# A change to a kernel

A Trainium2 kernel in Tile. Each change is traced through the code before it is run; then its result is given, and at the end why.

## The inputs

From the reference program:

~~~python
D_MODEL = 1024
BATCH = 1
SEQ = 512
DEPTH = 2
DEC_BATCH = 8
DEC_SEQ = 4
PAST_LEN = 4096
PAGE_SIZE = 128
N_AB = (DEPTH + 1) // 2
N_SSD = DEPTH // 2
ML_HEADS = 4
ML_DK = D_MODEL // 16
ML_DV = D_MODEL // 8
ML_QK = ML_HEADS * ML_DK
ML_V = ML_HEADS * ML_DV
GLA_HEADS = 4
GLA_DK = D_MODEL // 16
GLA_DV = D_MODEL // 8
GLA_QK = GLA_HEADS * GLA_DK
GLA_V = GLA_HEADS * GLA_DV
GLA_RANK = 16
GLA_TAU = 16.0
MIX_WIDTH = ML_V + GLA_V
AB_SPLITS = (ML_QK, ML_QK, ML_V, ML_V, ML_HEADS, ML_HEADS,
             GLA_QK, GLA_QK, GLA_V, GLA_V, GLA_RANK)
AB_IN = 2 * ML_QK + 2 * ML_V + 2 * ML_HEADS + 2 * GLA_QK + 2 * GLA_V + GLA_RANK
SSD_INNER = 2 * D_MODEL
SSD_HEADDIM = 64
SSD_HEADS = SSD_INNER // SSD_HEADDIM
SSD_STATE = 128
SSD_GROUPS = 4
SSD_HPG = SSD_HEADS // SSD_GROUPS
SSD_CONV = 4
SSD_CONV_DIM = SSD_INNER + 2 * SSD_GROUPS * SSD_STATE
SSD_IN = SSD_INNER + SSD_CONV_DIM + SSD_HEADS
D_FF = 4 * D_MODEL
CHUNK = 64
DN_ALPHA = (2 * DEPTH) ** 0.25
~~~

The reference program's inputs, by name, type and shape:

~~~text
x_prompt: float32 [1, 512, 1024]
x_sample: float32 [8, 4, 1024]
state_mlstm_C: float32 [1, 8, 4, 64, 128]
state_mlstm_n: float32 [1, 8, 4, 64]
state_mlstm_m: float32 [1, 8, 4]
state_gla_S: float32 [1, 8, 4, 64, 128]
state_ssd_h: float32 [1, 8, 32, 64, 128]
state_ssd_conv: float32 [1, 8, 3, 3072]
ab_w_in: float32 [1, 1024, 3096]
ab_ig_bias: float32 [1, 4]
ab_fg_bias: float32 [1, 4]
ab_ml_norm: float32 [1, 512]
ab_gla_wa2: float32 [1, 16, 256]
ab_gla_ba: float32 [1, 256]
ab_gla_norm: float32 [1, 512]
ab_w_out: float32 [1, 1024, 1024]
ssd_w_in: float32 [1, 1024, 5152]
ssd_conv_w: float32 [1, 4, 3072]
ssd_conv_b: float32 [1, 3072]
ssd_dt_bias: float32 [1, 32]
ssd_a_log: float32 [1, 32]
ssd_d: float32 [1, 32]
ssd_norm: float32 [1, 2048]
ssd_w_out: float32 [1, 2048, 1024]
mlp_w1: float32 [2, 1024, 4096]
mlp_w2: float32 [2, 4096, 1024]
ln_mix_g: float32 [2, 1024]
ln_mix_b: float32 [2, 1024]
ln_mlp_g: float32 [2, 1024]
ln_mlp_b: float32 [2, 1024]
~~~

## The kernel

This version passes the check below. Parts that the changes do not touch are left out, as marked.

~~~python
from contextlib import ExitStack, nullcontext
import numpy as np
import concourse.bass as bass
import concourse.tile as tile
from concourse import mybir
from concourse._compat import with_exitstack
F32 = mybir.dt.float32
F32R = mybir.dt.float32r
U32 = mybir.dt.uint32
AF = mybir.ActivationFunctionType
ALU = mybir.AluOpType
AX = mybir.AxisListType
PSUM = bass.MemoryType.PSUM
P = 128
D = 1024
KT = 8
NP = 512
NB, LS = 8, 4
NS = NB * LS
T = NP + NS
TH = T // 2
PB = NP - TH
HALVES = ((0, TH), (TH, T))
ALPHA = 4.0 ** 0.25
EPS = 1e-5
BIG = 1e38
# ... lines 27 to 32 stand in the diff
    i = np.arange(P)
    c["ident"] = np.eye(P)
# ... lines 35 to 49 left out
    c["smask"] = (s // LS == t // LS) & (s <= t)
# ... lines 51 to 53 left out
    c["seqm"] = (i % 32)[:, None] // LS == np.arange(NB)[None]
    r = np.ones(T); r[NP::LS] = 0
    c["rmask"] = np.broadcast_to(r, (P, T))
# ... lines 57 to 60 left out
    off, cols = {}, []
# ... lines 62 to 69 left out
def _sconsts():
# ... lines 71 to 75 left out
    off, cols, n = {}, [], 0
# ... lines 77 to 82 left out
class WeightStream:
    def __init__(self, tc, raw, hl, bufs):
        self.tc, self.nc, self.raw, self.hl, self.bufs = tc, tc.nc, raw, hl, bufs
        self.blocks, self.tiles, self.done, self.used = [], [], 0, 0
# ... lines 87 to 102 left out
            w = self.raw.tile([P, kt, P], F32, tag="wraw", name="wraw")
            nc.sync.dma_start(out=w, in_=src)
            hi = pool.tile([P, kt, P], F32R, tag="whi", name="whi")
# ... lines 106 to 112 left out
    def next(self):
        look = self.bufs + (self.extra_bufs if self.extra_phase is not None else 0)
        while self.done < len(self.blocks) and len(self.tiles) < self.used + look:
            self._emit()
        t = self.tiles[self.used]
        self.tiles[self.used] = None
        self.used += 1
        return t
@with_exitstack
def trunk_kernel(ctx, tc, a, stages=("ab", "mlp0", "ssd", "mlp1")):
    nc = tc.nc
    V, S, G, TE = nc.vector, nc.scalar, nc.gpsimd, nc.tensor
    cst = ctx.enter_context(tc.tile_pool(name="cst", bufs=1))
    raw = ctx.enter_context(tc.tile_pool(name="raw", bufs=3))
    hl = ctx.enter_context(tc.tile_pool(name="hl", bufs=HLB))
    psd = ctx.enter_context(tc.tile_pool(name="psd", bufs=3, space=PSUM))
    psm = ctx.enter_context(tc.tile_pool(name="psm", bufs=5, space=PSUM))
    def pm(name):
        return psm.tile([P, 512], F32, tag="m", name=name)
# ... lines 132 to 153 left out
    xh = [cst.tile([P, KT, TH], F32R, name=f"xh{h}") for h in range(2)]
    xl = [cst.tile([P, KT, TH], F32R, name=f"xl{h}") for h in range(2)]
    ones = cst.tile([P, P], F32, name="ones")
    V.memset(ones, 1.0)
# ... lines 158 to 160 left out
    def split(hi, lo, src):
        S.copy(hi, src)
        V.tensor_tensor(lo, src, hi.bitcast(F32), ALU.subtract)
    def take_x(pool, bufs=12):
        for h in range(2):
            ws.ahead(h + 1)
            with tc.high_priority():
                for k in range(0, KT, 2):
                    t = pool.tile([P, 2, TH], F32, tag="ft", name="xin", bufs=bufs)
                    nc.sync.dma_start(out=t, in_=a["xT"][h, :, k:k + 2])
                    split(xh[h][:, k:k + 2], xl[h][:, k:k + 2], t)
        ws.ahead(3)
        nc.sync.dma_start(out=lnp, in_=a["lnp"])
    def new_xf(pool, src):
        for h in range(2):
# ... lines 176 to 192 stand in the diff
            ps = pm("psd") if wide[0] and turn[0] % 2 else psd.tile([P, 512], F32, tag="d", name="psd")
        n = kt * 3
        i = 0
        hi, lo = w
# ... lines 197 to 207 stand in the diff
            with tc.high_priority():
                evac(hf, ps[:, :TH])
    def xrhs(k, hf):
        return xh[hf][:, k, :], xl[hf][:, k, :]
    def phase(ntile, rhs, kt, evac, head=0, tail=0, after=None):
        def group(ms):
            wt = [ws.next() for _ in ms]
            for hf in range(2):
                for m, w in zip(ms, wt):
                    dense(w, rhs, kt, hf, lambda h, p, m=m: evac(m, h, p))
                if after is not None and ms[-1] == ntile - 1:
                    after(hf)
        if head:
            group(list(range(head)))
        for m in range(head, ntile - tail):
            group([m])
        if tail:
            group(list(range(ntile - tail, ntile)))
    def residual(first, ln=None):
        def ev(m, hf, ps):
            x = xf[hf][:, m]
            if first:
                V.scalar_tensor_tensor(x, x, ALPHA, ps, ALU.mult, ALU.add)
            else:
                V.tensor_tensor(x, x, ps, ALU.add)
            if ln is not None:
                if m == 1:
                    sums[hf] = ln.tile([P, TH], F32, tag="lns", name="lns", bufs=2)
                    G.tensor_tensor(sums[hf], xf[hf][:, 0], x, ALU.add)
                elif 1 < m < KT - 1:
                    G.tensor_tensor(sums[hf], sums[hf], x, ALU.add)
        return ev
    sums = [None, None]
    def layernorm(hf, i, pool, out=None):
# ... lines 242 to 261 left out
        S.activation(rs, rs, AF.Exp, scale=-0.5)
        for k in range(KT):
            xk, gk, bk = x[:, k], g[:, k:k + 1], b[:, k:k + 1]
# ... lines 265 to 275 left out
    def mlp(l, pool, xp, out):
        for c in range(4):
            hid = {}
            def ev1(m, hf, ps):
# ... lines 280 to 282 left out
                c0, c1 = HALVES[hf]
# ... lines 284 to 287 left out
            def hrhs(k, hf):
                c0, c1 = HALVES[hf]
# ... lines 290 to 296 left out
    def ab(pool):
# ... lines 298 to 309 left out
        selt = pool.tile([P, 4, P], F32, tag="sc", name="selt", bufs=4)
        nc.sync.dma_start(out=selt, in_=a["sel"])
        S.copy(selr, selt)
# ... lines 313 to 319 left out
        n0 = pool.tile([P, 2, NB], F32, name="n0", bufs=1)
        nc.sync.dma_start(out=n0, in_=a["n0"])
# ... lines 322 to 325 left out
        def sc(name, shape=(P, NP)):
            return pool.tile(list(shape), F32, tag="sc", name=name, bufs=4)
        def small(name, shape, tag=None, bufs=1):
            return pool.tile(list(shape), F32, tag=tag or name, name=name, bufs=bufs)
        def rows_bc(r):
            S.copy(rb[0:4], r)
            V.tensor_tensor(rb[32:36], r, rb[0:4].bitcast(F32), ALU.subtract)
        def row_bc(h):
            p = pm("rowbc")
            for j in range(2):
# ... lines 336 to 341 stand in the diff
        def tokmajor(key, h):
            x = fm[key + "v", h]
            if h == 0:
# ... lines 345 to 368 stand in the diff
            x = fm[key][:, c0:c1]
            n1 = min(c1, NP)
            if kind in ("gq", "mk"):
                S.mul(x, ps, 0.125)
            elif kind in ("mo", "gg"):
                S.activation(x, ps, AF.Abs)
                S.activation(x, x, AF.Exp, scale=-1.0)
                S.activation(x, x, AF.Ln, bias=1.0)
                V.scalar_tensor_tensor(x, ps, 0.0, x, ALU.min, ALU.subtract)
# ... lines 378 to 393 stand in the diff
            st = small("bst", [P, 4, 6], bufs=2)
            mv = small("bmv", [P, 4, 2], bufs=2)
            for i in range(4):
                for j in range(i + 1):
                    TE.matmul(num[i], sT[:, i] if j == i else sT[:, (4, 7, 9)[j] + i - j - 1], vt[key][:, j, h, :w],
                              start=j == 0, stop=j == i)
                V.bn_stats(st[:, i], num[i][:, :128])
                V.bn_aggr(mv[:, i], st[:, i])
            mean, var = mv[:, :, 0], mv[:, :, 1]
            f = small("hf", [P, 4], bufs=2)
            nb = small("hb", [P, 4], bufs=2)
            if enm is None:
                S.activation(f, var, AF.Ln, bias=epsc)
                S.activation(f, f, AF.Exp, scale=-0.5)
            else:
                r = small("hr", [P, 4], bufs=2)
                for k in range(2):
                    d = pp[k][:, :260].rearrange("p (i c) -> p i c", i=2)[:, :, 128]
                    V.tensor_tensor(r[:, 2 * k:2 * k + 2], d, enm[:, 2 * k:2 * k + 2], ALU.max)
                    V.scalar_tensor_tensor(r[:, 2 * k:2 * k + 2], d, -1.0, r[:, 2 * k:2 * k + 2], ALU.mult, ALU.max)
                V.reciprocal(r, r)
                V.tensor_tensor(f, r, r, ALU.mult)
                V.tensor_tensor(f, f, var, ALU.mult)
                S.activation(f, f, AF.Ln, bias=epsc)
                S.activation(f, f, AF.Exp, scale=-0.5)
                V.tensor_tensor(f, f, r, ALU.mult)
            V.scalar_tensor_tensor(nb, mean, -1.0, f, ALU.mult, ALU.mult)
# ... lines 421 to 437 stand in the diff
            for q in range(2):
                p = pm("fst")
                for b in range(4):
                    TE.matmul(p[:, :260], kdt[q][:, b], vt[key][:, b, 2 * q:2 * q + 2].rearrange("p e c -> p (e c)"),
                              start=b == 0, stop=b == 3)
                st = pool.tile([P, 130], F32, tag="pst", name="pst", bufs=2)
                for e in range(2):
                    r = slice(64 * e, 64 * e + 64)
                    S.copy(st[r], p[r, 130 * e:130 * e + 130])
                nc.sync.dma_start(out=outs[:, q], in_=st[:, :128])
                if key == "m":
                    nc.sync.dma_start(out=a["p_n"][:, q:q + 1], in_=st[:, 128:129])
        def sample(key, q_, ksT, kstk, w, wl0, cols, den):
            st_in, st_out = a["C0" if key == "m" else "S0"], a["s_C" if key == "m" else "s_S"]
            vs = vraw[key]
            pbd = small("pbd", [P, 4, NS])
            V.tensor_tensor(pbd, ksT[:, None, :].broadcast_to([P, 4, NS]), hmask[:, :, None].broadcast_to([P, 4, NS]), ALU.mult)
            qz = small("qz", [P, 2, 2, NS])
            for q in range(2):
                qw = small("qw", [P, NS])
# ... lines 458 to 473 stand in the diff
                    nb = b1 - b0
# ... lines 475 to 480 stand in the diff
                    V.tensor_tensor(c0[q][:, b0:b1], c0[q][:, b0:b1], uv[:, :, :128], ALU.add)
                    if key == "m":
                        V.tensor_copy(nn[:, b0:b1], uv[:, :, 128])
                if key == "m":
                    nw = small("nw", [P, NB])
                    V.tensor_tensor(nw, n0[:, q], wl0[:, q], ALU.mult)
# ... lines 487 to 514 stand in the diff
                S.activation(f, f, AF.Ln, bias=epsc, scale=1.0 / 128)
                S.activation(f, f, AF.Exp, scale=-0.5)
                V.tensor_tensor(f, f, r, ALU.mult)
            else:
                S.activation(f, var[:, :P], AF.Ln, bias=epsc, scale=1.0 / 128)
                S.activation(f, f, AF.Exp, scale=-0.5)
# ... lines 521 to 527 stand in the diff
            for q in range(2):
                A = ft("A")
                t = ft("lat")
                for hf in range(2):
                    c0, c1 = HALVES[hf]
                    p = pm("la")
                    TE.matmul(p[:, :TH], wa2[:, q * P:(q + 1) * P], gate[:, c0:c1], start=True, stop=True)
                    S.activation(t[:, c0:c1], p[:, :TH], AF.Abs, bias=ba[:, q:q + 1])
                    V.tensor_scalar(A[:, c0:c1], p[:, :TH], ba[:, q:q + 1], 0.0, ALU.add, ALU.min)
                S.activation(t, t, AF.Exp, scale=-1.0)
                S.activation(t, t, AF.Ln, bias=1.0)
# ... lines 539 to 544 stand in the diff
            sst = small("sst", [P, NS], bufs=1)
            gla["sst"] = sst
            A, Q, K = gla["A"], [fm["gq", i] for i in range(2)], [fm["gk", i] for i in range(2)]
            zk = []
            for j in range(2):
                z = pool.tile([P, NP], F32, name=f"zk{j}", bufs=1)
                G.memset(z, 0.0)
                zk.append(z)
            skz = [pool.tile([P, 2, 4, NS], F32, name=f"skz{j}", bufs=1) for j in range(2)]
            for j in range(2):
                G.memset(skz[j], 0.0)
            n = 0
            for q in range(2):
                sT = gla["sT"][q] = pool.tile([P, 2, 10, P], F32, tag="sT", name="sT", bufs=2)
# ... lines 559 to 564 stand in the diff
                        TE.matmul(p[:, b * P:(b + 1) * P], K[q][:, b * P:(b + 1) * P], qm[:, e, b * P:(b + 1) * P],
                                  start=True, stop=True)
                    V.tensor_tensor(sT[:, e, 0:4], p.rearrange("p (b c) -> p b c", b=4),
                                    ident[:, None, :].broadcast_to([P, 4, P]), ALU.mult)
                for L in LEVELS[::-1] + (128, 256):
# ... lines 570 to 573 left out
                    F = sc("F")
                    Fv = F.rearrange("p (n u l) -> p n u l", u=2, l=L)
                    V.tensor_tensor(F.rearrange("p (n c) -> p n c", n=nb), A[q][:, :NP].rearrange("p (n c) -> p n c", n=nb),
                                    Av[:, :, 0, L - 1:L].broadcast_to([P, nb, 2 * L]), ALU.subtract)
# ... lines 578 to 581 left out
                    for e in range(2):
                        V.tensor_tensor(zq[:, :, e].rearrange("p b (n l) -> p b n l", l=L),
                                        Fv[:, :, 1].rearrange("p (b n) l -> p b n l", b=256 // m),
# ... lines 585 to 590 stand in the diff
                            TE.matmul(p[:, 2 * m * b:2 * m * (b + 1)], z[:, 2 * m * b:2 * m * b + P],
                                      zq[:, b].rearrange("p e t -> p (e t)"), start=True, stop=True)
                        pv = p.rearrange("p (b e t) -> p e b t", e=2, t=m)
                        if L < 64:
                            mask = C(f"lv{L}", "p (n l) -> p n l", l=L)[:, None].broadcast_to([P, 4, nb // 4, L])
                            for e in range(2):
                                V.copy_predicated(sT[:, e, 0:4].rearrange("p b (n u l) -> p b n u l", u=2, l=L)[:, :, :, 1],
                                                  mask.bitcast(U32), pv[:, e].rearrange("p b (n l) -> p b n l", l=L))
                        elif L == 64:
                            S.copy(sT[0:64, :, 0:4, 64:], pv[0:64])
                        else:
                            S.copy(sT[:, :, 4:10:5], pv)
                    else:
                        for i in range(2):
                            p = pm("gs")
                            TE.matmul(p, z[:, i * P:(i + 1) * P], zq[:, 0].rearrange("p e t -> p (e t)"), start=True, stop=True)
                            S.copy(sT[:, :, 5 + 2 * i:7 + 2 * i], p.rearrange("p (e b t) -> p e b t", e=2, b=2))
# ... lines 608 to 613 stand in the diff
                kt = pool.tile([P, 4, P], F32, tag="kdt", name="kdt", bufs=2)
                S.copy(kt, p.rearrange("p (b c) -> p b c", b=4))
                gla["kst"].append(kt)
            for L, mk in ((0, "seye"), (1, "sl1"), (2, "sl2")):
                z = skz[L % 2]
                zq = small("szq", [P, 2, NS])
                for q in range(2):
                    As, Qs, Ks = A[q][:, NP:], Q[q][:, NP:], K[q][:, NP:]
                    if L:
                        F = small("sF", [P, NS])
                        Fv = F.rearrange("p (n u l) -> p n u l", u=2, l=L)
                        Asv = As.rearrange("p (n u l) -> p n u l", u=2, l=L)
                        V.tensor_tensor(F.rearrange("p (n c) -> p n c", c=2 * L), As.rearrange("p (n c) -> p n c", c=2 * L),
                                        Asv[:, :, 0, L - 1:L].broadcast_to([P, NS // (2 * L), 2 * L]), ALU.subtract)
# ... lines 628 to 632 left out
                    else:
# ... lines 634 to 639 stand in the diff
                if L:
                    V.copy_predicated(sst, C(mk).bitcast(U32), p[:, :NS])
                else:
                    V.tensor_tensor(sst, p[:, :NS], C(mk), ALU.mult)
        def gla_last(q):
# ... lines 645 to 653 stand in the diff
            kz = small("gkz", [P, 2, 4, NS], bufs=1)
            G.memset(kz, 0.0)
            kstk = small("gkstk", [P, 2, P], bufs=1)
            for q in range(2):
                As = A[q][:, NP:].rearrange("p (b t) -> p b t", t=LS)
                last = As[:, :, LS - 1:LS]
                S.activation(w[:, q], A[q][:, NP:], AF.Exp, scale=1.0 / 16)
                S.activation(wl0[:, q, :, None], last, AF.Exp, scale=1.0 / 16)
                d = small("gdl", [P, NB, LS])
                V.tensor_tensor(d, last.broadcast_to([P, NB, LS]), As, ALU.subtract)
                d = d.rearrange("p b t -> p (b t)")
# ... lines 665 to 674 stand in the diff
            z, t, b = rw[0:4], rw[32:36], rw[64:68]
            V.tensor_copy(z, gate[32:36])
            S.activation(t, z, AF.Abs)
# ... lines 678 to 680 left out
            V.tensor_tensor_scan(out=b, data0=C("rmask")[32:36], data1=t, initial=0.0, op0=ALU.mult, op1=ALU.add)
            uw = pool.tile([P, T], F32, name="uw", bufs=1)
            G.memset(uw, 0.0)
            u = uw[0:4]
            V.tensor_tensor(u, gate[0:4], b, ALU.subtract)
            u1 = z
            V.tensor_copy(u1, u)
            V.tensor_tensor(u1[:, NP::LS], u[:, NP::LS], m0, ALU.max)
            M = t
            V.tensor_scalar(M, C("rmask")[0:4], 1.0, BIG, ALU.subtract, ALU.mult)
            V.tensor_tensor_scan(out=M, data0=M, data1=u1, initial=0.0, op0=ALU.add, op1=ALU.max)
            m = b
            V.tensor_tensor(m, b, M, ALU.add)
            nc.sync.dma_start(out=a["p_m"], in_=m[:, NP - 1:NP])
            ms = small("ms", [4, NB])
            V.tensor_copy(ms, m[:, NP + LS - 1::LS])
            nc.sync.dma_start(out=a["s_m"], in_=ms)
            enm = uw[64:68]
            S.activation(enm, m, AF.Exp, scale=-1.0)
            ml["enm"] = enm
            wl = uw[32:36]
            V.tensor_scalar(wl[:, :NP], u[:, :NP], M[:, NP - 1:NP], None, ALU.subtract)
            Ms = M[:, NP:].rearrange("p (b t) -> p b t", t=LS)
            V.tensor_tensor(wl[:, NP:].rearrange("p (b t) -> p b t", t=LS), u[:, NP:].rearrange("p (b t) -> p b t", t=LS),
                            Ms[:, :, LS - 1:LS].broadcast_to([4, NB, LS]), ALU.subtract)
            S.activation(wl, wl, AF.Exp)
            nM = uw[96:100]
            V.tensor_scalar(nM, M, -1.0, None, ALU.mult)
            nMs = small("nMs", [4, NS])
            wi = small("wi", [4, NB, LS])
            V.tensor_tensor(wi, m0[:, :, None].broadcast_to([4, NB, LS]), Ms, ALU.subtract)
            S.activation(wi, wi, AF.Exp)
            wl0 = pool.tile([4, NB], F32, name="wl0", bufs=1)
# ... lines 714 to 719 stand in the diff
            cols = pool.tile([P, 4, 68], F32, name="cols", bufs=1)
            V.tensor_copy(cols, p.rearrange("p (b c) -> p b c", b=4)[:, :, :68])
            ml["cols"] = cols
            bd = sc("bd")[0:4, :384].rearrange("p (j h t) -> p j h t", j=3, h=4)
            wls = small("wls", [4, NS])
            V.tensor_copy(wls, wl[:, NP:])
            for j, r in enumerate((u[:, NP:], wls, enm[:, NP:])):
                V.tensor_tensor(bd[:, j], r[:, None, :].broadcast_to([4, 4, NS]), i4[0:4, :, None].broadcast_to([4, 4, NS]), ALU.mult)
            p = pm("sc")
            for j in range(2):
                TE.matmul(p[:, 2 * j:2 * j + 2], bd[:, j].rearrange("p h t -> p (h t)"), ones[0:4, 0:2], start=True, stop=True)
            TE.matmul(p[:, 32:64], hstk[0:4], nMs, start=True, stop=True)
            TE.matmul(p[:, 128:256], ones[0:4], bd[:, 2].rearrange("p h t -> p (h t)"), start=True, stop=True)
            for q in range(2):
                TE.matmul(p[:, 64 + 32 * q:96 + 32 * q], hfeat[0:4, q], wi.rearrange("p b t -> p (b t)"), start=True, stop=True)
                TE.matmul(p[:, 4 + 8 * q:12 + 8 * q], hfeat[0:4, q], wl0, start=True, stop=True)
            sv = pool.tile([P, 256], F32, name="sv", bufs=1)
# ... lines 737 to 743 stand in the diff
            if e == 0:
                ml["E"] = pool.tile([P, 2, 10, P], F32, tag="sT", name="E", bufs=2)
            E = ml["E"][:, e]
            for i in range(4):
                u = cols[:, i, h:h + 1]
                V.tensor_scalar(E[:, i], bc[:, i * P:(i + 1) * P], u, 0.0, ALU.add, ALU.min)
                if i < 3:
                    o = (4, 7, 9)[i]
                    S.activation(E[:, o:o + 3 - i].rearrange("p b c -> p (b c)"), bc[:, (i + 1) * P:], AF.Exp, bias=u)
            S.activation(E[:, 0:4], E[:, 0:4], AF.Exp)
            G.affine_select(out=E[:, 0:4], in_=E[:, 0:4], pattern=[[0, 4], [1, P]], compare_op=ALU.is_ge, fill=0.0,
                            base=0, channel_multiplier=-1)
# ... lines 756 to 761 stand in the diff
            V.tensor_tensor(E[:, 0:4], E[:, 0:4], p.rearrange("p (b c) -> p b c", b=4), ALU.mult)
            p = pm("mo1")
            TE.matmul(p[:, :384], kz[:, :P], Q[:, P:NP], start=True, stop=True)
            V.tensor_tensor(E[:, 4:7], E[:, 4:7], p[:, :384].rearrange("p (b c) -> p b c", b=3), ALU.mult)
            p = pm("mo2")
# ... lines 767 to 778 stand in the diff
                kt = pool.tile([P, 4, P], F32, tag="kdt", name="kdt", bufs=2)
# ... lines 780 to 791 stand in the diff
                    V.tensor_scalar(kz[:, q, 2 * q + e], K[q][:, NP:], hm[:, e:e + 1], None, ALU.mult)
                TE.matmul(p[:, :NS], kz[:, q].rearrange("p h t -> p (h t)"), Q[q][:, NP:], start=q == 0, stop=q == 1)
            E = small("sE", [P, NS])
            V.tensor_scalar(E, sv[:, 32:64], sv[:, 0:1], 0.0, ALU.add, ALU.min)
            S.activation(E, E, AF.Exp)
# ... lines 797 to 808 stand in the diff
                dense(w, xrhs, KT, hf, lambda h, p, m=m: evac(m, h, p))
        for m, key in enumerate(order[:-4]):
            if m >= HEAD:
# ... lines 812 to 832 stand in the diff
        con = pool.tile([P, SCONSTS.shape[1]], F32, name="scon", bufs=1)
# ... lines 834 to 840 left out
        for i in range(2):
            t = pool.tile([P, 8, P], F32, name=f"xz{i}", bufs=1)
            G.memset(t, 0.0)
            xz.append(t)
        return con, prm, cv0, xz
    def ssd(pool, ypool, dram, right, ahead, consts):
        conv = ExitStack()
        cpool = conv.enter_context(tc.tile_pool(name="conv", bufs=1, side="right", reuse_waits="tile"))
# ... lines 849 to 860 left out
        rows = pool.tile([P, T], F32, tag="E", name="rows", bufs=2)
        cols = pool.tile([P, 5, 96], F32, name="scols", bufs=1)
        dec = pool.tile([P, 32, 12], F32, name="dec", bufs=1)
# ... lines 864 to 870 left out
                t = pool.tile([P, 4, TQ], F32, tag="fm", name="dtq", bufs=4)
# ... lines 872 to 898 left out
            rm = pool.tile([32, T], F32, tag="fm", name="rm", bufs=4)
# ... lines 900 to 953 left out
        def group(g, Bf, Cf):
# ... lines 955 to 966 left out
            for b in range(5):
                n = P if b < 4 else NS
                tk = slice(b * P, b * P + n)
                E = pool.tile([P, 8, P], F32, tag="E", name="E", bufs=2)
                E = E[:n, :, :n]
# ... lines 972 to 1050 left out
        def ev_z(g, j):
            def ev(hf, ps):
                c0, c1 = HALVES[hf]
# ... lines 1054 to 1096 left out
            Bf = pool.tile([P, T], F32, tag="fm", name="Bf", bufs=4)
            Cf = pool.tile([P, T], F32, tag="fm", name="Cf", bufs=4)
# ... lines 1099 to 1122 left out
        hpool = right.enter_context(tc.tile_pool(name="ssdh", bufs=1, side="right", reuse_waits="tile"))
# ... lines 1124 to 1141 left out
    def ssd_out(Y, yh, sqs, parts, norms, pool, xp, ypool):
# ... lines 1143 to 1145 left out
        yh.append(pool.tile([P, 4, T], F32R, name="yh1", bufs=1))
        parts(1, yh[1], None)
        lows.append(ypool.tile([P, 4, T], F32R, tag="Y", name="yl1", bufs=4))
        parts(1, yh[1], lows[1])
        def add(g):
            res = residual(g == 0)
            def ev(m, hf, ps):
                t = pool.tile([P, TH], F32, tag="ot", name="ot", bufs=2)
                V.tensor_tensor(t, ps, sqs[g, hf], ALU.mult)
                res(m, hf, t)
            return ev
# ... lines 1157 to 1159 left out
        for ms in ([0, 1, 2, 3], [4], [5], [6], [7]):
            wt = [ws.next() for _ in ms]
            for hf in range(2):
                for m, w in zip(ms, wt):
                    for g in range(2):
                        dense(w, rhs, 4, hf, lambda h, p: add(g)(m, h, p), 4 * g)
            if ms[0] == 0:
                norms((2, 3))
                for g in (2, 3):
                    for hf in range(2):
                        for j in range(4):
                            y = Y[g][:, j, slice(*HALVES[hf])]
                            G.tensor_tensor(y, y, sqs[g, hf], ALU.mult)
                    parts(g, lambda j, hf: xh[hf][:, 4 * g - 8 + j], lambda j, hf: xl[hf][:, 4 * g - 8 + j])
        phase(8, xrhs, KT, residual(False, xp), tail=TAIL, after=lambda hf: launch(layernorm(hf, 2, xp)))
# ... lines 1175 to 1177 left out
    while n < len(stages):
        st = stages[n]
        src = spill
        with ExitStack() as stk:
            if st == "ssd":
                right = stk.enter_context(ExitStack())
                ypool = right.enter_context(tc.tile_pool(name="ssdy", bufs=1, side="right", reuse_waits="tile"))
                dram = right.enter_context(tc.tile_pool(name="ssdd", bufs=1, space=bass.MemoryType.DRAM))
                if n == 0:
                    consts = ssd_consts(left.enter_context(tc.tile_pool(name="ssdc", bufs=1, reuse_waits="tile")))
                with tc.tile_pool(name="ssd", bufs=1, reuse_waits="tile") as pool:
                    if n == 0:
                        with tc.tile_pool(name="xin", bufs=1) as p2:
                            take_x(p2, 2)
# ... lines 1192 to 1198 stand in the diff
            xp = stk.enter_context(tc.tile_pool(name=f"x{n}", bufs=1, side="right" if st == "ab" else "left", reuse_waits="tile"))
            new_xf(xp, src)
            order = stk.enter_context(ExitStack())
            order.enter_context(tc.manual_schedule(engines={mybir.EngineType.PE}))
            wide[0] = False
            if st == "ab":
                with tc.tile_pool(name="hlxa", bufs=HLX, reuse_waits="tile") as hlx:
                    ws.lend(hlx, "abo", HLX)
                    phase(8, xrhs, KT, residual(True, xp), tail=TAIL, after=lambda hf: launch(layernorm(hf, 0, xp)))
                n += 1
            elif st == "ssd":
                with tc.tile_pool(name="ssdo", bufs=1, reuse_waits="tile") as pool, \
                        tc.tile_pool(name="hlxs", bufs=2, reuse_waits="tile") as hlx:
# ... lines 1212 to 1215 left out
            if n < len(stages) and stages[n].startswith("mlp"):
                with tc.tile_pool(name=stages[n], bufs=1, reuse_waits="tile") as pool, \
                        tc.tile_pool(name="hlxm" + stages[n], bufs=HLX, reuse_waits="tile") as hlx:
                    ws.lend(hlx, stages[n], HLX)
                    mlp(int(stages[n][3]), pool, xp, a["yT"] if n + 1 == len(stages) else None)
                    if n + 1 < len(stages):
                        ws.lend(None, None, 0)
                        ahead = [(ws.next(), psd.tile([P, 512], F32, tag="d", name="psd") if m < 3 else pm("psd"))
# ... lines 1224 to 1226 left out
                    flush()
# ... lines 1228 to 1244 left out
def layout(i):
# ... lines 1246 to 1253 left out
    sp = dict(mq=(0, 256), mk=(256, 512), mv=(512, 1024), mo=(1024, 1536), mi=(1536, 1540), mf=(1540, 1544),
              gq=(1544, 1800), gk=(1800, 2056), gv=(2056, 2568), gg=(2568, 3080), ga=(3080, 3096))
# ... lines 1256 to 1303 left out
    return dict(y_prompt=y[:NP].reshape(1, NP, D), y_sample=y[NP:].reshape(NB, LS, D),
                p_C=r["p_C"].transpose(1, 0, 2).reshape(1, 1, 4, 64, P), p_n=r["p_n"].T.reshape(1, 1, 4, 64),
                p_m=r["p_m"].reshape(1, 1, 4), p_S=r["p_S"].transpose(1, 0, 2).reshape(1, 1, 4, 64, P),
                s_C=st(r["s_C"]), s_n=r["s_n"].transpose(2, 1, 0).reshape(1, NB, 4, 64),
                s_m=r["s_m"].T.reshape(1, NB, 4), s_S=st(r["s_S"]),
                p_h=r["p_h"].transpose(0, 2, 1).reshape(1, 1, 32, 64, P),
# ... lines 1310 to 1327 left out
~~~

## The check

Each version is built for the chip and then run in the instruction-level simulator with its race detector on. The run must end, and the outputs must be finite and agree with the reference within bounds. A version can fail by a data race, a semaphore race, a deadlock, NaN or inf, wrong values, a read of memory that it has not written, or a refusal by the build. The simulator fills memory that was never written with NaN and refuses most reads of bytes that still belong to an earlier tile. Tile gives a tile its slot at its first write; tiles of one tag take their slots in the order in which the code first writes them, while other ready work may be reordered; a deadlock over slots is found when the kernel is built.

## Change 1, to the kernel above

~~~diff
--- before.py
+++ after.py
@@ -27,6 +27,7 @@
 HLB, HLX = 5, 4
 HEAD, TAIL = 5, 5
 LNW = 8, 24, 50
+W = dict(dec=12, gates=60, sc=12, lev=16, v=8, kd=8, out=20, end=12, c0=20, u=10, s=12, ml=14)
 LEVELS = (64, 32, 16, 8, 4, 2, 1)
 def _consts():
     c = {}
@@ -176,17 +177,25 @@
             xf[h] = pool.tile([P, KT, TH], F32, name=f"xf{h}", bufs=1)
             if src is not None:
                 S.dma_start(out=xf[h], in_=src[h])
-    tasks, last = [], [None]
+    lanes, last = {}, [None]
     turn, wide = [0], [False]
-    def launch(gen):
-        tasks.append([next(gen), gen])
-    def advance():
-        tasks[0][0] = next(tasks[0][1], None)
-        if tasks[0][0] is None:
-            tasks.pop(0)
+    def launch(gen, lane="norm"):
+        lanes.setdefault(lane, []).append([next(gen), gen])
+    def advance(q):
+        q[0][0] = next(q[0][1], None)
+        if q[0][0] is None:
+            q.pop(0)
+    def tick():
+        for q in lanes.values():
+            if q and q[0][0] > 0:
+                q[0][0] -= 1
+            elif q:
+                advance(q)
     def flush():
-        while tasks:
-            advance()
+        while any(lanes.values()):
+            for q in lanes.values():
+                if q:
+                    advance(q)
     def dense(w, rhs, kt, hf, evac, k0=0, ps=None):
         if ps is None:
             turn[0] += 1
@@ -197,11 +206,7 @@
         for k in range(k0, k0 + kt):
             rh, rl = rhs(k, hf)
             for wt, rt in ((hi, rh), (hi, rl), (lo, rh)):
-                if tasks:
-                    if tasks[0][0] == 0:
-                        advance()
-                    else:
-                        tasks[0][0] -= 1
+                tick()
                 last[0] = TE.matmul(ps[:, :TH], wt[:, k, :], rt, start=i == 0, stop=i == n - 1).ins
                 i += 1
         if evac is not None:
@@ -336,6 +341,10 @@
                 TE.matmul(p[:, 256 * j:256 * j + 256], selr[:, h], rb[:, 256 * j:256 * j + 256], start=True, stop=True)
             return p
         gate = ft("gate")
+        ready = set()
+        def need(*keys):
+            while not ready.issuperset(keys):
+                yield 0
         fm = {}
         vt = {}
         vraw = {}
@@ -345,24 +354,29 @@
                 vt[key] = pool.tile([P, 4, 4, 130], F32, tag="vt", name="vt", bufs=2)
                 G.memset(vt[key][:, :, :, 128:], 1.0)
                 vraw[key] = pool.tile([P, 4, NS], F32, tag="vs", name="vs", bufs=1)
+            yield W["v"]
             p = pm("vtr")
             for b in range(4):
                 TE.transpose(p[:, b * P:(b + 1) * P], x[:, b * P:(b + 1) * P], ident)
             S.copy(vt[key][:, :, h, :128], p.rearrange("p (b c) -> p b c", b=4))
             G.tensor_copy(vraw[key][:, h], x[:, NP:])
             if h == 3:
+                yield W["v"]
                 p = pm("vstk")
                 TE.transpose(p[:, :P], vraw[key].rearrange("p h t -> p (h t)"), ident)
                 st = pool.tile([P, 130], F32, tag="vstk", name="vstk", bufs=2)
                 V.memset(st[:, 128:], 1.0)
                 S.copy(st[:, :128], p[:, :P])
                 vraw[key] = st
+                ready.add(key + "vt")
         def evac(m, hf, ps):
             key = order[m]
             c0, c1 = HALVES[hf]
             kind, i = key
             if kind == "gate":
                 S.activation(gate[:, c0:c1], ps, AF.Identity, bias=gbias)
+                if hf == 1:
+                    ready.add(key)
                 return
             if hf == 0:
                 fm[key] = ft(kind)
@@ -378,16 +392,13 @@
                 S.activation(x, x, AF.Exp)
                 if kind == "gg":
                     V.tensor_tensor(x, x, ps, ALU.mult)
-                mx = gla if kind == "gg" else ml
-                cg = mx["cg"][i]
-                G.tensor_tensor(cg[:, c0:n1], cg[:, c0:n1], x[:, :n1 - c0], ALU.mult)
-                if hf == 1:
-                    V.tensor_tensor(mx["y"][:, i], mx["y"][:, i], x[:, PB:], ALU.mult)
             else:
                 S.copy(x, ps)
+            if hf == 1:
+                ready.add(key)
         order = [("gate", 0)] + [(k, i) for k, n in (("gq", 2), ("gk", 2), ("gv", 4), ("mq", 2), ("mk", 2),
                                                      ("mv", 4), ("gg", 4), ("mo", 4)) for i in range(n)]
-        def head_out(key, h, sT, enm=None):
+        def head_out(mx, key, h, sT, enm=None):
             pp = [pm("num"), pm("num")]
             w = 128 if enm is None else 130
             num = [pp[i // 2][:, 130 * (i % 2):130 * (i % 2) + w] for i in range(4)]
@@ -421,17 +432,23 @@
             hn = sc("hn")
             for i in range(4):
                 S.activation(hn[:, i * P:(i + 1) * P], num[i][:, :128], AF.Identity, scale=f[:, i:i + 1], bias=nb[:, i:i + 1])
+            yield
             p = pm("hot")
             for i in range(4):
                 TE.transpose(p[:, i * P:(i + 1) * P], hn[:, i * P:(i + 1) * P], ident)
             cg = ft("cg", NP)
             V.tensor_scalar(cg, p, gn[key][:, h:h + 1], None, ALU.mult)
-            return cg
+            mx["cg"].append(cg)
+            yield
         def finish(mx, kk, hf):
             c0, c1 = HALVES[hf]
             n = min(c1, NP) - c0
             for h in range(4):
-                split(xh[hf][:, kk + h, :n], xl[hf][:, kk + h, :n], mx["cg"][h][:, c0:c0 + n])
+                cg, x = mx["cg"][h][:, c0:c0 + n], fm["gg" if mx is gla else "mo", h][:, c0:c1]
+                G.tensor_tensor(cg, cg, x[:, :n], ALU.mult)
+                split(xh[hf][:, kk + h, :n], xl[hf][:, kk + h, :n], cg)
+                if hf == 1:
+                    V.tensor_tensor(mx["y"][:, h], mx["y"][:, h], x[:, PB:], ALU.mult)
             if hf == 1:
                 split(xh[1][:, kk:kk + 4, PB:], xl[1][:, kk:kk + 4, PB:], mx["y"])
         def final_state(kdt, key, outs):
@@ -458,16 +475,35 @@
                 V.tensor_tensor(qw, q_[q][:, NP:], w[:, q], ALU.mult)
                 for e in range(2):
                     V.tensor_scalar(qz[:, q, e], qw, hm[:, e:e + 1], None, ALU.mult)
+            c0 = []
+            for q in range(2):
+                t = pool.tile([P, NB, 128], F32, tag="z4", name="c0", bufs=2)
+                S.dma_start(out=t, in_=st_in[:, q])
+                c0.append(t)
+            yield W["c0"]
             num = pm("snum")
             nv = num[:, :P].rearrange("p (h t) -> p h t", h=4)
             TE.matmul(num[:, :P], vs[:, :128], pbd.rearrange("p h t -> p (h t)"), start=True, stop=False)
-            c0 = [None, None]
             for q in range(2):
-                c0[q] = pool.tile([P, NB, 128], F32, tag="z4", name="c0", bufs=2)
-                S.dma_start(out=c0[q], in_=st_in[:, q])
                 for b in range(NB):
                     TE.matmul(nv[:, 2 * q:2 * q + 2, LS * b:LS * b + LS], c0[q][:, b], qz[:, q, :, LS * b:LS * b + LS],
                               start=False, stop=q == 1 and b == NB - 1)
+            y = small("sy", [P, P])
+            S.copy(y, num[:, :P])
+            d = None
+            if key == "m":
+                d = pm("sden")
+                TE.matmul(d[:, :P], ones, pbd.rearrange("p h t -> p (h t)"), start=True, stop=False)
+                for q in range(2):
+                    qn = small("qn", [P, 2, NB, LS])
+                    V.tensor_tensor(qn, qz[:, q].rearrange("p e (b t) -> p e b t", b=NB),
+                                    n0[:, q, None, :, None].broadcast_to([P, 2, NB, LS]), ALU.mult)
+                    TE.matmul(d[:, 64 * q:64 * q + 64], ones, qn.rearrange("p e b t -> p (e b t)"), start=False, stop=q == 1)
+                r = small("sr", [P, P])
+                S.activation(r, d[:, :P], AF.Abs)
+                V.tensor_tensor(r, r, den[:, :P], ALU.max)
+                V.reciprocal(r, r)
+            for q in range(2):
                 G.tensor_tensor(c0[q], c0[q], wl0[:, q, :, None].broadcast_to([P, NB, 128]), ALU.mult)
                 nn = small("nn", [P, NB])
                 for b0, b1 in ((0, 3), (3, 6), (6, 8)):
@@ -475,6 +511,7 @@
                     vm = sc("vm", [P, nb, 130])
                     G.tensor_tensor(vm, vs[:, None, :].broadcast_to([P, nb, 130]),
                                     seqm[:, b0:b1, None].broadcast_to([P, nb, 130]), ALU.mult)
+                    yield W["u"]
                     u = pm("supd")
                     TE.matmul(u[:, :130 * nb], kstk[:, q], vm.rearrange("p b c -> p (b c)"), start=True, stop=True)
                     uv = u[:, :130 * nb].rearrange("p (b c) -> p b c", b=nb)
@@ -487,28 +524,17 @@
                     V.tensor_tensor(nn, nn, nw, ALU.add)
                     nc.sync.dma_start(out=a["s_n"][:, q], in_=nn)
                 nc.sync.dma_start(out=st_out[:, q], in_=c0[q])
-            y = small("sy", [P, P])
-            S.copy(y, num[:, :P])
+            yield W["s"]
             mu = pm("smu")
             TE.matmul(mu[:, :P], ones, y, start=True, stop=True)
             V.scalar_tensor_tensor(y, mu[:, :P], -1.0 / 128, y, ALU.mult, ALU.add)
             sq = small("ssq", [P, P])
             S.activation(sq, y, AF.Square)
+            yield W["s"]
             var = pm("svar")
             TE.matmul(var[:, :P], ones, sq, start=True, stop=True)
             f = small("sf", [P, P])
             if key == "m":
-                d = pm("sden")
-                TE.matmul(d[:, :P], ones, pbd.rearrange("p h t -> p (h t)"), start=True, stop=False)
-                for q in range(2):
-                    qn = small("qn", [P, 2, NB, LS])
-                    V.tensor_tensor(qn, qz[:, q].rearrange("p e (b t) -> p e b t", b=NB),
-                                    n0[:, q, None, :, None].broadcast_to([P, 2, NB, LS]), ALU.mult)
-                    TE.matmul(d[:, 64 * q:64 * q + 64], ones, qn.rearrange("p e b t -> p (e b t)"), start=False, stop=q == 1)
-                r = small("sr", [P, P])
-                S.activation(r, d[:, :P], AF.Abs)
-                V.tensor_tensor(r, r, den[:, :P], ALU.max)
-                V.reciprocal(r, r)
                 r2 = small("sr2", [P, P])
                 V.tensor_tensor(r2, r, r, ALU.mult)
                 V.tensor_tensor(f, r2, var[:, :P], ALU.mult)
@@ -521,7 +547,7 @@
             V.tensor_tensor(y, y, f, ALU.mult)
             y4 = y.rearrange("p (h t) -> p h t", h=4)
             V.tensor_tensor(y4, y4, gn[key][:, :, None].broadcast_to([P, 4, NS]), ALU.mult)
-            return y4
+            (gla if key == "g" else ml)["y"] = y4
         gla = {}
         def gla_decay():
             gla["A"] = []
@@ -539,6 +565,7 @@
                 V.tensor_tensor(t, A, t, ALU.subtract)
                 V.tensor_tensor_scan(out=A, data0=C("rmask"), data1=t, initial=0.0, op0=ALU.mult, op1=ALU.add)
                 gla["A"].append(A)
+                yield W["dec"]
         def gla_scores():
             gla["sT"] = {}
             gla["kst"] = []
@@ -559,6 +586,7 @@
                 qm = pool.tile([P, 2, NP], F32, tag="z4", name="qm", bufs=2)
                 for e in range(2):
                     S.activation(qm[:, e], Q[q][:, :NP], AF.Identity, scale=hm[:, e:e + 1])
+                yield W["sc"]
                 for e in range(2):
                     p = pm("gd")
                     for b in range(4):
@@ -585,6 +613,7 @@
                                         qm[:, e].rearrange("p (b n u l) -> p b n u l", b=256 // m, u=2, l=L)[:, :, :, 1], ALU.mult)
                     V.tensor_tensor(z.rearrange("p (n u l) -> p n u l", u=2, l=L)[:, :, 0],
                                     K[q][:, :NP].rearrange("p (n u l) -> p n u l", u=2, l=L)[:, :, 0], Fv[:, :, 0], ALU.mult)
+                    yield W["lev"]
                     if L <= 128:
                         p = pm("gs")
                         for b in range(256 // m):
@@ -608,6 +637,7 @@
                 kd = sc("kd")
                 S.activation(kd, A[q][:, :NP], AF.Exp, bias=gla_last(q), scale=-1.0 / 16)
                 V.tensor_tensor(kd, kd, K[q][:, :NP], ALU.mult)
+                yield W["kd"]
                 p = pm("kdt")
                 for b in range(4):
                     TE.transpose(p[:, b * P:(b + 1) * P], kd[:, b * P:(b + 1) * P], ident)
@@ -634,6 +664,7 @@
                         V.tensor_copy(zq[:, q], Qs)
                         for e in range(2):
                             V.tensor_scalar(z[:, q, 2 * q + e], Ks, hm[:, e:e + 1], None, ALU.mult)
+                yield W["kd"]
                 p = pm("ss")
                 for q in range(2):
                     TE.matmul(p[:, :NS], z[:, q].rearrange("p h t -> p (h t)"), zq[:, q], start=q == 0, stop=q == 1)
@@ -645,9 +676,17 @@
             t = small("alast", [P, 1])
             V.tensor_scalar(t, gla["A"][q][:, NP - 1:NP], 1.0 / 16, None, ALU.mult)
             return t
-        def gla_out():
-            gla["cg"] = [head_out("g", h, gla["sT"][h // 2][:, h % 2]) for h in range(4)]
-            final_state(gla["kst"], "g", a["p_S"])
+        def pipeline(gens, gap):
+            todo, live = list(gens), []
+            while todo or live:
+                if todo:
+                    live.append(todo.pop(0))
+                for g in list(live):
+                    if next(g, "end") == "end":
+                        live.remove(g)
+                    else:
+                        yield gap
+        def gla_samples():
             A, K = gla["A"], [fm["gk", i] for i in range(2)]
             w = small("gw", [P, 2, NS], bufs=1)
             wl0 = small("gwl0", [P, 2, NB], bufs=1)
@@ -665,10 +704,11 @@
                 S.activation(d, d, AF.Exp, scale=1.0 / 16)
                 for e in range(2):
                     V.scalar_tensor_tensor(kz[:, q, 2 * q + e], K[q][:, NP:], hm[:, e:e + 1], d, ALU.mult, ALU.mult)
+                yield W["kd"]
                 p = pm("gkt")
                 TE.transpose(p[:, :P], kz[:, q].rearrange("p h t -> p (h t)"), ident)
                 S.copy(kstk[:, q], p[:, :P])
-            gla["y"] = sample("g", [fm["gq", i] for i in range(2)], gla["sst"], kstk, w, wl0, None, None)
+            yield from sample("g", [fm["gq", i] for i in range(2)], gla["sst"], kstk, w, wl0, None, None)
         ml = {}
         def ml_gates():
             rw = pool.tile([P, T], F32, name="rw", bufs=1)
@@ -714,6 +754,7 @@
             V.tensor_copy(wl0, wi[:, :, LS - 1])
             V.tensor_copy(nMs, nM[:, NP:])
             ml["nM"] = nM
+            yield W["gates"]
             p = pm("uwt")
             for b_ in range(4):
                 TE.transpose(p[:, b_ * P:(b_ + 1) * P], uw[:, b_ * P:(b_ + 1) * P], ident)
@@ -737,7 +778,7 @@
             V.tensor_copy(sv[:, :20], p[:, :20])
             V.tensor_copy(sv[:, 32:256], p[:, 32:256])
             ml["sv"] = sv
-        def ml_scores(h):
+        def ml_head(h):
             q, e = h // 2, h % 2
             cols = ml["cols"]
             bc = row_bc(h)
@@ -756,6 +797,7 @@
             K, Q = fm["mk", q], fm["mq", q]
             kz = sc("kz")
             S.activation(kz, K[:, :NP], AF.Identity, scale=hm[:, e:e + 1])
+            yield W["ml"]
             p = pm("md")
             for i in range(4):
                 TE.matmul(p[:, i * P:(i + 1) * P], kz[:, i * P:(i + 1) * P], Q[:, i * P:(i + 1) * P], start=True, stop=True)
@@ -767,12 +809,12 @@
             TE.matmul(p[:, :256], kz[:, P:2 * P], Q[:, 2 * P:NP], start=True, stop=True)
             TE.matmul(p[:, 256:384], kz[:, 2 * P:3 * P], Q[:, 3 * P:NP], start=True, stop=True)
             V.tensor_tensor(E[:, 7:10], E[:, 7:10], p[:, :384].rearrange("p (b c) -> p b c", b=3), ALU.mult)
-            return E
-        def ml_out():
-            rows_bc(ml["nM"][:, :NP])
-            ml["cg"] = [head_out("m", h, ml_scores(h), ml["cols"][:, :, 64 + h]) for h in range(4)]
+            yield W["ml"]
+            yield from head_out(ml, "m", h, E, ml["cols"][:, :, 64 + h])
+        def ml_last():
             kts = []
             for q in range(2):
+                yield W["kd"]
                 p = pm("mkt")
                 for b in range(4):
                     TE.transpose(p[:, b * P:(b + 1) * P], fm["mk", q][:, b * P:(b + 1) * P], ident)
@@ -780,12 +822,15 @@
                 V.tensor_tensor(kt.rearrange("p b (e c) -> p b e c", e=2), p.rearrange("p (b e c) -> p b e c", b=4, e=2),
                                 ml["cols"][:, :, 32 + 2 * q:34 + 2 * q, None].broadcast_to([P, 4, 2, 64]), ALU.mult)
                 kts.append(kt)
+            yield W["end"]
             final_state(kts, "m", a["p_C"])
+        def ml_samples():
             sv = ml["sv"]
             K, Q = [fm["mk", i] for i in range(2)], [fm["mq", i] for i in range(2)]
             kz = small("gkz", [P, 2, 4, NS], bufs=1)
             G.memset(kz, 0.0)
             kstk = small("gkstk", [P, 2, P], bufs=1)
+            yield W["kd"]
             p = pm("mss")
             for q in range(2):
                 for e in range(2):
@@ -797,12 +842,40 @@
             V.tensor_tensor(E, E, C("smask"), ALU.mult)
             V.tensor_tensor(E, E, p[:, :NS], ALU.mult)
             for q in range(2):
+                yield W["kd"]
                 p = pm("mkt2")
                 TE.transpose(p[:, :P], kz[:, q].rearrange("p h t -> p (h t)"), ident)
                 V.tensor_scalar(kstk[:, q], p[:, :P], sv[:, 2:3], None, ALU.mult)
             w = sv[:, 64:128].rearrange("p (q t) -> p q t", q=2)
             wl0 = sv[:, 4:20].rearrange("p (q b) -> p q b", q=2)
-            ml["y"] = sample("m", Q, E, kstk, w, wl0, None, sv[:, 128:256])
+            yield from sample("m", Q, E, kstk, w, wl0, None, sv[:, 128:256])
+        def gla_lane():
+            gla["cg"] = []
+            yield from need(("gate", 0))
+            yield W["dec"]
+            yield from gla_decay()
+            yield from need(("gq", 1), ("gk", 1))
+            yield from gla_scores()
+            yield from need("gvt")
+            yield from pipeline([head_out(gla, "g", h, gla["sT"][h // 2][:, h % 2]) for h in range(4)], W["out"])
+            yield W["end"]
+            final_state(gla["kst"], "g", a["p_S"])
+            ready.add("gla")
+            yield from gla_samples()
+            yield from need("ml")
+            yield from ml_samples()
+        def ml_lane():
+            ml["cg"] = []
+            yield from need(("gate", 0))
+            yield from ml_gates()
+            yield from need("gla", ("mq", 1), ("mk", 1))
+            rows_bc(ml["nM"][:, :NP])
+            ready.add("mscores")
+            yield from pipeline([ml_head(h) for h in range(4)], W["ml"])
+            yield from ml_last()
+            ready.add("ml")
+        launch(gla_lane(), "gla")
+        launch(ml_lane(), "ml")
         heads = [ws.next() for _ in range(HEAD)]
         for hf in range(2):
             for m, w in enumerate(heads):
@@ -812,21 +885,14 @@
                 w = ws.next()
                 for hf in range(2):
                     dense(w, xrhs, KT, hf, lambda h, p, m=m: evac(m, h, p))
-            if key == ("gate", 0):
-                gla_decay()
-                ml_gates()
-            elif key[0] in ("gv", "mv"):
-                tokmajor(key[0][0], key[1])
-            if key == ("gk", 1):
-                gla_scores()
-            elif key == ("gv", 3):
-                gla_out()
-            elif key == ("mv", 3):
-                ml_out()
+            if key[0] in ("gv", "mv"):
+                launch(tokmajor(key[0][0], key[1]), "v")
         tails = [ws.next() for _ in range(4)]
         for hf in range(2):
             for m, w in enumerate(tails, len(order) - 4):
                 dense(w, xrhs, KT, hf, lambda h, p, m=m: evac(m, h, p))
+            if hf == 0:
+                flush()
             finish(gla, 4, hf)
             finish(ml, 0, hf)
     def ssd_consts(pool):
@@ -1192,7 +1258,8 @@
                     out = ssd(pool, ypool, dram, right, ahead, consts)
                 left.close()
             if st == "ab":
-                with tc.tile_pool(name="ab", bufs=1, reuse_waits="tile") as pool:
+                with tc.tile_pool(name="ab", bufs=1, reuse_waits="tile") as pool, \
+                        tc.manual_schedule(engines={mybir.EngineType.PE}):
                     ab(pool)
                 if "ssd" in stages:
                     consts = ssd_consts(left.enter_context(tc.tile_pool(name="ssdc", bufs=1, reuse_waits="tile")))
~~~

### Trace

1. Hunks in order.
- `W`: trace-time yield weights.
- `lanes`, `tick`, `flush`: several generator queues, each stepped once per dense matmul.
- `dense`: calls `tick()`.
- `ready`, `need`: a Python set of keys.
- `tokmajor`: becomes a generator and sets `gvt` or `mvt`; tags "m", "vt", "vs", "vstk".
- `evac`: sets keys; the gate multiplies on `cg` and `y` leave.
- `head_out`: two yields, appends `cg`.
- `finish`: takes over the gate multiplies and reads `fm["gg"/"mo", h]`.
- `sample`: `c0` loads (tag "z4", bufs 2) move up; `sy`, `sden`, `sr` move ahead of the state update.
- Yields in `gla_decay`, `gla_scores`, `gla_samples`, `ml_gates`, `ml_head`, `ml_last`, `ml_samples`; tags "sc" (4), "sT" (2), "kdt" (2), "m" (5).
- `pipeline`, `gla_lane`, `ml_lane`, launches, `flush()` at `hf == 0`.
- `manual_schedule` for PE around `ab`.

2. Tick count. One dense call has 8×3 = 24 ticks, one full tile 48. `order` is gate 0, gq 1-2, gk 3-4, gv 5-8, mq 9-10, mk 11-12, mv 13-16, gg 17-20, mo 21-24. The heads use ticks 1-240; gate hf 1 is evacuated at 144, gq1 at 192, gk1 at 240. Tile m ≥ 5 ends at 240+48(m−4): gv3 at 432, mq1 528, mk1 624, mv0 672, mv1 720, mv2 768, mv3 816, gg3 1008. Tail hf 0 ends at 1104, then `flush()`. A yield of k costs k+1 ticks.

3. Is `None` ever yielded to `advance`? The bare yields of `head_out` pass through `pipeline`, where `next(g, "end")` returns None and `yield gap` follows. `advance` sees only integers or exhaustion, so no lane is dropped early.

4. GLA lane. `gla_decay` runs at 158, 171, and ends at 184; `need` holds until 241. Per q, `gla_scores` has one yield of 13 ticks, nine levels of 17 (7 in `LEVELS` plus 128, 256) and one of 9: 175. Two q end at 591, and the three sample levels add 27, giving 618. `gvt` was set near 450. The GLA pipeline yields 8 times at 21 ticks: 786. `W["end"]` adds 13, so `final_state` and `ready.add("gla")` fall at about 799.

5. Does `ml_lane` wait for `vt["m"]`? It waits on `need("gla", ("mq", 1), ("mk", 1))`; `mvt` is set but never needed. Timing decides. In the same tick 799 the lane starts. Pipeline steps cost 15 ticks: 799 h0a, 814 h0b, 829 h1a, 844 h0c, 859 h1b, 874 h2a, 889 h1c, 904 h2b, 919 h3a, 934 h0 end and h2c, 949 h3b, 964 h1 end and h3c. Step c is the first segment of `head_out` (the `num` matmuls); the end step follows a fourth step d (`hot`).

6. Step 5 omitted the d steps; recounted by round. Round 1: h0a. Round 2: h0b, h1a. Round 3: h0c, h1b, h2a. Round 4: h0d, h1c, h2b, h3a. Round 5: h0 ends, h1d, h2c, h3b. So h0c is at 844 and h3a at 919, after h0d, h1c, h2b. Head h of `vt["m"]` is written 9 ticks after its tile: 681, 729, 777, 825, and `vraw["m"]` becomes the stack at 834. Every read of `vt["m"][:, j, h]` is traced at 844 or later, behind its write. The missing `need("mvt")` does no harm at these weights.

7. Slots of tag "sT", bufs 2. The two GLA `sT` tiles are last read by `head_out` before 799. `ml["E"]` is allocated at h0a and again at h2a. The first takes a freed slot, and the second takes the other. Each head keeps its own local view `E = ml["E"][:, e]`; h1a runs before h2a replaces the entry, and h3a after it. The views are right.

8. Slots of tag "sc", bufs 4, with both lanes interleaved. `kz` lives from step a to step b, `hn` from c to d; `vm` from `gla_samples` lives over one yield of 11 ticks. At h2a: `hn0` (read at h0d) and `kz2`, with `kz1` read at h1b. At h1c: `kz2`, `hn1`. At h3a: `hn1`, `kz3`. At h2c: `kz3`, `hn2`, since h1d came first. The peak is 2 from the ml lane plus 1 `vm`, which is 3 of 4. The GLA pipeline holds at most `hn(h)` and `hn(h+1)`. No new tile waits on a reader that is traced later.

9. PSUM tag "m", bufs 5, with PE in program order. Is a bank held over a yield? `bc` is consumed inside h-a, `pp` inside c, `num` by `S.copy(y, num[:, :P])` in the same segment, `d` by `S.activation(r, d[:, :P], AF.Abs)`, `mu` and `var` directly after their matmuls. Each segment's readers depend only on earlier-traced work, so a later matmul that needs a slot gets it. The dense accumulator is read after its 24 matmuls; with `wide[0]` False it has tag "d" and pins none of these slots, and one segment needs `pp` two at once.

10. A lane matmul now lands inside an open dense accumulation. The Trainium skill, PSUM — Partial Sum Buffer, states that `first_mm` clears bits only in the bank holding its output. The lane tiles are `[P, 512]` fp32, one whole bank each, and live beside the dense tile, so the dense bank's bits stay set. In `sden` the `start=True` matmul covers columns 0-127, and the two following ones add on 0-63 and 64-127.

11. Tag "z4", bufs 2. `qm` for q = 0, 1 is dead by 591. Both `c0` of the GLA sample then fill the tag; they are released by `dma_start(out=st_out[:, q], in_=c0[q])`, traced before `ml_samples` on the same lane. The moved `G.tensor_tensor(c0[q], c0[q], wl0...)` is traced after the `snum` matmuls that read the unscaled state, as needed.

12. Tags "kdt" and small tiles. `gla["kst"]` is read by `final_state` at 799, before `ml_last` allocates two more. `sy` is requested with `bufs=1` in both `sample` calls: the GLA `y` is now read only in `finish(gla, 4, 1)`, which is traced after the ml `sy` is written in `flush()` or earlier. In the passing version it was also read late: `split(..., mx["y"])` stood in `finish` at hf 1, after both samples, so two `sy` tiles were already live together. Lines 298-321 and the `ft` definition are left out. The printed `small` gives tag "sy" one slot, which disagrees with a passing version unless the allocator can place the second write later; the ml `y` is needed only by `finish(ml, 0, 1)`, after the GLA `split`, so reordering allowed it.

13. Does that survive PE order? The ml `y` write waits for the release of the GLA `y`, whose last reader is `split(xh[1][:, 4:8, PB:], ...)`. That split overwrites `xh[1]`, so it waits for all hf 1 tail matmuls, which read `xh[1]`. `flush()` runs at `hf == 0`, so `TE.matmul(mu[:, :P], ones, y, ...)` of the ml sample is traced before the hf 1 tails. `tc.manual_schedule(engines={PE})` now keeps PE in traced order. The cycle: `smu` needs ml `y`; ml `y` needs slot "sy"; the slot needs the GLA split and the multiply by `fm["gg"]`; the split needs the hf 1 tails; these stand behind `smu` on PE. Without the manual schedule the tails could pass `smu`.

14. The number of "ft" slots is left out; all `gg`, `mo` and `cg` tiles now live until `finish`, which can only add slot pressure.

15. Weighing. Steps 3 to 11 close. Step 13 gives a cycle through the single slot of "sy" on every schedule that keeps PE in program order, and a slot deadlock is found at build, before any simulation. The forecast is a deadlock.

Verdict before the run: it deadlocks (chance of passing: 9 in 100).

### Result

The version deadlocked.

~~~text
DeadlockException: Deadlock detected!
Tile whi_2515 (needed by I-2517, InstTensorCopy from kernel.py::108) is waiting for a slot of tag 'whi' (without tag= or offset=, a tile's tag is its name) of pool 'hl' (bufs=5); all of that tag's slots are held by whi_1909, whi_2110, whi_2264, whi_2379, whi_2509.
Tile wraw_3079 (needed by I-3080, InstDMACopy from kernel.py::105) is waiting for a slot of tag 'wraw' (without tag= or offset=, a tile's tag is its name) of pool 'raw' (bufs=3); all of that tag's slots are held by wraw_2513, wraw_2519, wraw_2525.
Tile sy_2791 (needed by I-2792, InstTensorCopy from kernel.py::492) is waiting for a slot of tag 'sy' (without tag= or offset=, a tile's tag is its name) of pool 'ab' (bufs=1); all of that tag's slots are held by sy_1997.
If the tiles on a line above must be live at the same time, raise bufs= for their tag or give some of them another tag.
  line 1390, in kernel: with tile.TileContext(nc, schedule_with_timeline_sim=True) as tc:
~~~

## Trying a fix

Step 13 found this fault: sy_2791, the ml sample's y, waits at the S.copy of line 492 for sy_1997, the GLA y, in the one slot. The whi and wraw waits follow from the stalled tails. The repair tried here supplies a second sy slot.

~~~diff
--- before.py
+++ after.py
@@ -489,5 +489,5 @@
                     TE.matmul(nv[:, 2 * q:2 * q + 2, LS * b:LS * b + LS], c0[q][:, b], qz[:, q, :, LS * b:LS * b + LS],
                               start=False, stop=q == 1 and b == NB - 1)
-            y = small("sy", [P, P])
+            y = small("sy", [P, P], bufs=2)
             S.copy(y, num[:, :P])
             d = None
~~~

Two sy tiles are written in all, so neither waits for the other and PE can pass smu to the hf 1 tails. The mo tiles are first written before the ml y, and the message names no other tag of pool ab, which speaks against a hidden slot wait. The cost is 128 x 4 = 512 bytes per partition. The left-out allocations may leave too little room, and numerical agreement and races are still untested, but a pass is likely. Chance of passing: 84 in 100.

The patched version passed the check.

The run confirms that the second `sy` slot removes the deadlock and that space suffices, a doubt the try rested on left-out allocations; it also showed no race or wrong value. The patched version was not run on a chip. The patch cures the fault for the check: it adds no order and keeps the whole change, giving up only 512 bytes per partition.

## Why change 1 failed

The rule comes from the message: tiles that must be live at the same time need that many slots of their tag. The earlier kernel had the same allocation and the same late split over `xh[1]`. What likely protected it was the absence of a fixed PE order in `ab`, which let the hf 1 tails pass the `smu` matmul; no run tested this separately.

On a chip. The build stops while the instructions are being ordered, so no program exists and nothing reaches a chip.

The trace in hindsight. Step 13 decided it, by the right cause. Step 6 is false in "h0c is at 844 and h3a at 919": h0c falls at 799+3×15 = 844, but h3a is the tenth step, 799+9×15 = 934. Step 5 carries the same 919, and its entries from 889 on are false, because it leaves out the d steps (889 is h0d, 904 h1c, 919 h2b). Step 12 is false in "two `sy` tiles were already live together": with one slot they were live one after the other. Step 12 is also false in "the ml `y` is needed only by `finish(ml, 0, 1)`": the `smu` matmul reads it, as step 13 uses, and in the earlier kernel the multiply in `evac` for `mo` at hf 1 read it too. Step 12's "is now read only in `finish(gla, 4, 1)`" holds only for reads outside `sample`: the GLA sample's own `smu` matmul reads its `y` as well. Step 12 also calls lines 298-321 left out, but lines 310-312 and 320-321 are printed. Step 9 is false in "Each segment's readers depend only on earlier-traced work": the ml sample's `S.copy(y, num[:, :P])` waits for the `sy` slot, which is released by the GLA split that is traced later. Step 14 rests on the left-out `ft`. The pass of the patched version, with only `sy` changed, settles the doubts on `ft` slots and the missing `need("mvt")` for the simulator.

To carry over. When a change fixes PE to traced order or moves a tile's last reader later, list each tag that is allocated more often than its `bufs`, and check whether the release of an earlier tile depends on a matmul traced after one that needs the tile waiting for its slot.
